# A change to a kernel

A Trainium2 kernel in Tile for eight cores. Each change is traced through the code before it is run; then its result is given, and at the end why.

## The inputs

From the reference program:

~~~python
D_MODEL = 2048
BATCH = 1
SEQ = 256
DEPTH = 1
H_A = 8
KV_A = 2
HPG_A = H_A // KV_A
HD_A = 128
L_CMP = 32
STRIDE_CMP = 16
L_SEL = 64
N_SEL = 8
WIN_A = 512
H_B = 8
KV_B = 2
HPG_B = H_B // KV_B
HD_B = 64
WIN_B = 128
H_C = 4
HD_C = 128
BLK_C = 256
TOPK_C = 3
Q_BLOCK = 128
GATHER_CHUNK = 64
N_GROUPS = 4
EXP_PER_GROUP = 8
N_EXPERTS = N_GROUPS * EXP_PER_GROUP
D_EXPERT = 256
TOPK_EXPERT = 2
LN_EPS = 1e-5
NEG_INF = -1e30
Q_A_W = H_A * HD_A
KV_A_W = 3 * 2 * KV_A * HD_A
GATE_A_W = 3 * H_A
Q_B_W = H_B * HD_B
KV_B_W = KV_B * HD_B
C_W = H_C * HD_C
MERGE_W = 3 * D_MODEL
IN_WIDTHS = (Q_A_W, KV_A_W, GATE_A_W, Q_B_W, KV_B_W, KV_B_W, C_W, C_W, C_W, MERGE_W)
D_IN = sum(IN_WIDTHS)
kernel_name = 'hybrid_nsa_swa_moba_hmoe'
~~~

The reference program's inputs, by name, type and shape, before any split over the cores:

~~~text
x: bfloat16 [1, 256, 2048]
w_in: bfloat16 [1, 2048, 11032]
nsa_cmp_pos: bfloat16 [1, 2, 32, 128]
nsa_cmp_w: bfloat16 [1, 2, 32, 128, 128]
sink_b: bfloat16 [1, 8]
w_br_a: bfloat16 [1, 1024, 2048]
w_br_b: bfloat16 [1, 512, 2048]
w_br_c: bfloat16 [1, 512, 2048]
w_out: bfloat16 [1, 2048, 2048]
ln1_g: bfloat16 [1, 2048]
ln1_b: bfloat16 [1, 2048]
w_group: bfloat16 [1, 2048, 4]
b_group: bfloat16 [1, 4]
w_router: bfloat16 [1, 2048, 32]
b_router: bfloat16 [1, 32]
w_gate: bfloat16 [1, 32, 2048, 256]
w_up: bfloat16 [1, 32, 2048, 256]
w_down: bfloat16 [1, 32, 256, 2048]
ln2_g: bfloat16 [1, 2048]
ln2_b: bfloat16 [1, 2048]
~~~

## The kernel

This version passes the check below. Parts that the changes do not touch are left out, as marked.

~~~python
import contextlib
import numpy as np
import ml_dtypes
from concourse import mybir
import concourse.bass as bass
BF = mybir.dt.bfloat16
F32 = mybir.dt.float32
ACT = mybir.ActivationFunctionType
ALU = mybir.AluOpType
AX = mybir.AxisListType
ds = bass.ds
CORES = ("core_a", "core_b", "hbm")
G8 = [list(range(8))]
ALPHA = 2.0 ** 0.25
EPS = 1e-5
NEG = -1e30
CAP = 64
WBUFS = 12
INF = 4
BIAS_W = 128 + 256 + 15 + 15 + 256 + 256
def input_shard_spec():
    return {
        "w_br_a": (None, None, CORES),
        "w_br_b": (None, None, CORES),
        "w_br_c": (None, None, CORES),
        "w_out": (None, CORES, None),
        "w_gate": (None, CORES, None, None),
        "w_up": (None, CORES, None, None),
        "w_down": (None, CORES, None, None),
    }
def _bias_table():
    out = np.zeros((8, 128, BIAS_W), np.float32)
    t0 = np.arange(128)[:, None]
    t1 = t0 + 128
    s = np.arange(256)[None, :]
    cpos = 16 * np.arange(15)[None, :] + 31
    for h in range(8):
        a = 2.0 ** -(h + 1)
        c = 2.0 ** (-2.0 * ((h // 2) + 1))
        tq = t0 + 128 * (h % 2)
        parts = [
# ... lines 42 to 48 left out
        out[h] = np.concatenate(parts, 1)
    return out.astype(ml_dtypes.bfloat16)
def _const_table():
    i = np.arange(128)
    r, c = i[:, None], i[None, :]
    return np.concatenate(
        [np.eye(128), np.tile(np.repeat(np.arange(CAP), 4)[None, :], (128, 1)), (r < c % 32) & (r < 32), (r < 32) & (c >= 0), r == c // 32], 1
    ).astype(np.float32).astype(ml_dtypes.bfloat16)
def _f32_table():
    i = np.arange(128)
    same = (i[:, None] % 32 == i[None, :] % 32) / 2048.0
    return np.concatenate([np.eye(128), same], 1).astype(np.float32)
def _index_table():
    out = np.zeros((8, 16), np.int32)
    out[:, 0] = [1536, 1792, 2048, 2304, 1024, 1280, 768, 3096]
    out[:, 1] = [2584, 2968, 0, 384, 3352, 3736, 4120, 4504]
    out[:, 2] = [2 + 16, 2 + 16, 2 + 16, 3 + 16, 3 + 16, 3 + 16, 12, 13]
    for pid in range(8):
        for r in range(8):
            m3 = 3 if pid in (2, 3) else 0
            out[pid, 3 + r] = ((pid + r // 2) & (3 - m3)) + (m3 & (r % 3))
    return out
def _scale_table():
    out = np.ones((8, 128, 8), np.float32)
    a, b = 128.0 ** -0.5, 0.125
    for core, scales in {6: {0: a, 1: a}, 0: {2: b, 3: b, 4: b}, 1: {2: b}, 2: {2: a, 3: a, 4: a}, 3: {2: a, 3: a, 4: a},
                         4: {2: a, 3: a, 4: a}, 5: {2: a}}.items():
        for j, v in scales.items():
            out[core, :, j] = v
    out[:, :, 5] = np.arange(128) >= 31
    return out
def kernel(tc, ins, outs):
    nc = tc.nc
    SYNC = mybir.DependencyInfo(mybir.DependencyClass.Sync, mybir.DependencyReason.DATA)
# ... lines 83 to 87 left out
    with contextlib.ExitStack() as es:
        wp = es.enter_context(tc.sbuf_pool(name="wp", bufs=WBUFS))
        one = es.enter_context(tc.sbuf_pool(name="one", bufs=1))
        psp = es.enter_context(tc.psum_pool(name="psp", bufs=8))
        def bank(name, shape, dt=F32):
            return psp.tile(shape, dt, name=name, tag="bank")
        def wtile(name, shape):
            return wp.tile(shape, BF, name=name, tag="w")
        stream = []
        tiny = []
        def wload(out, in_, inflight=3):
            if tiny:
                tload(*tiny.pop(0))
            d = nc.sync.dma_start(out=out, in_=in_)
            if len(stream) >= inflight:
                tc.add_manual_dep(d.ins, stream[-inflight].ins.name, SYNC, reason="pace")
            stream.append(d)
            return d
        def sload(out, in_):
            nc.scalar.dma_start(out=out, in_=in_)
        def tload(out, in_):
            nc.sync.dma_start(out=out, in_=in_)
        xn = one.tile([128, 2, 2048], BF, name="xn", tag="N")
        xv = ins["x"][0].rearrange("(c p) d -> p c d", p=128)
        cb = one.tile([128, 512 + 4 * CAP], BF, name="cb")
        sload(cb[:, 0:128], cb_d[:, 0:128])
        for c in range(2):
            for hb in range(2):
                sload(xn[:, c, hb * 1024:hb * 1024 + 1024], xv[:, c, hb * 1024:hb * 1024 + 1024])
        idb, iot = cb[:, 0:128], cb[:, 128:128 + 4 * CAP]
        tri, ones, selq = [cb[:, 128 + 4 * CAP + i * 128:256 + 4 * CAP + i * 128] for i in range(3)]
        sc = one.tile([128, 8], F32, name="sc")
        class Regs:
            def __init__(self, eng):
                self.pid = eng.partition_id()
                self.made = {}
            def __getattr__(self, k):
                if k not in self.made:
                    sa, pid = nc.s_assert_within, self.pid
                    self.made[k] = {
                        "grp": lambda: sa(pid >> 2, 0, 1),
                        "hlf": lambda: sa(pid >> 1, 0, 3),
                        "par": lambda: sa(pid & 1, 0, 1),
                        "six": lambda: sa((self.hlf + 1) >> 2, 0, 1),
                        "two": lambda: sa((self.hlf + 3) >> 2, 0, 1),
                        "mid": lambda: sa((self.hlf & 1) - self.six, 0, 1),
                        "third": lambda: sa((pid * 11) >> 5, 0, 2),
                    }[k]()
                return self.made[k]
        def late_sc():
            nc.scalar.dma_start(out=sc[:], in_=sc_d[ds(Regs(nc.scalar).pid, 1), :, :].rearrange("a p f -> p (a f)"))
        rok = sc[:, 5:6]
        def table(eng, pid_, col, lo, hi):
            return eng.value_load(tab_d[ds(pid_, 1), col:col + 1], min_val=lo, max_val=hi)
        rs = Regs(nc.sync)
        pid = rs.pid
# ... lines 144 to 150 left out
        for q in range(2):
            t = wtile(f"wib{q}", [128, 8, 384])
            for hf in range(2):
                kk = 8 * q + 4 * hf
                wload(t[:, 4 * hf:4 * hf + 4], wv[:, kk:kk + 4, ds(col_b, 384)], INF)
            wib.append(t)
        cw = one.tile([128, 2, 4, 128], BF, name="cw", tag="s4")
        for kv in range(2):
            wload(cw[:, kv], ins["nsa_cmp_w"][0, kv].rearrange("l d e -> d l e")[:, ds(pid * 4, 4), :], INF)
        cp8 = one.tile([8, 128], BF, name="cp8")
        for kv in range(2):
            tload(cp8[kv * 4:kv * 4 + 4, :], ins["nsa_cmp_pos"][0, kv][ds(pid * 4, 4), :])
        def wquarter(t, v, n=16):
            for q in range(0, n, 4):
                wload(t[:, q:q + 4], v[:, q:q + 4], INF)
        wmg = []
        def load_mg(i):
            t = wtile(f"wmg{i}", [128, 16, 256])
            for q in range(0, 16, 4):
                wload(t[:, q:q + 4], wv[:, q:q + 4, ds(4888 + i * 2048 + pid * 256, 256)], INF)
            wmg.append(t)
        load_mg(0)
        bias = one.tile([128, BIAS_W], BF, name="bias", tag="s6")
# ... lines 174 to 177 left out
        wga = one.tile([128, 16, 24], BF, name="wga")
        wload(wga[:], wv[:, :, 2560:2584], INF)
        snk = one.tile([128, 8], BF, name="snk")
        tload(snk[:], ins["sink_b"][0:1, :].partition_broadcast(128))
        tload(cb[:, 128:], cb_d[:, 128:])
        xo = one.tile([128, 512], BF, name="xo")
        lnr = one.tile([4, 4, 512], BF, name="lnr", tag="s7")
        rb = one.tile([128, 36], BF, name="rb")
        for q in range(4):
            tiny.append((xo[32 * q:32 * q + 32, :], ins["x"][0][ds(pid * 32, 32), q * 512:(q + 1) * 512]))
        for i, nm in enumerate(("ln1_g", "ln1_b", "ln2_g", "ln2_b")):
# ... lines 189 to 197 left out
        wbc = one.tile([128, 4, 256], BF, name="wbc")
# ... lines 199 to 201 left out
        for hf in range(4):
            wload(wo[:, hf // 2, hf % 2 * 1024:hf % 2 * 1024 + 1024], wov[:, hf // 2, hf % 2 * 1024:hf % 2 * 1024 + 1024], INF)
        cf = one.tile([128, 256], F32, name="cf")
        wload(cf[:], cf_d[:, :], INF)
        idf, blk = cf[:, 0:128], cf[:, 128:256]
        wrf = one.tile([128, 8, 2, 32], BF, name="wrf")
        wload(wrf[:], ins["w_router"][0].rearrange("(c p j) e -> p c j e", p=128, j=2), INF)
        wgf = one.tile([128, 8, 2, 4], BF, name="wgf")
        wload(wgf[:], ins["w_group"][0].rearrange("(c p j) e -> p c j e", p=128, j=2), INF)
        wg, wu, wd = [None] * 4, [None] * 4, [None] * 4
# ... lines 212 to 224 left out
        es.enter_context(tc.manual_schedule(engines={mybir.EngineType.PE, mybir.EngineType.Activation,
                                                     mybir.EngineType.DVE, mybir.EngineType.Pool}))
        wrm = one.tile([128, 512], BF, name="wrm", tag="th0")
        nc.vector.memset(wrm[:], 0.0)
        def warm(n, after=None):
            pw_ = bank("pwarm", [128, 512])
            for _ in range(n):
                nc.tensor.matmul(pw_[:], lhsT=wrm[:, 0:128], rhs=wrm[:], start=True, stop=True)
# ... lines 233 to 237 left out
        xT = one.tile([128, 16, 256], BF, name="xT", tag="X")
# ... lines 239 to 249 left out
        zs = one.tile([128, 6, 256], BF, name="zs", tag="s5")
        nc.gpsimd.memset(zs[:, 5:6], 0.0)
        zb = one.tile([128, 8, 256], BF, name="zb", tag="zb")
        om = one.tile([128, 640], BF, name="om")
        nc.gpsimd.memset(om[64:128, 384:640], 0.0)
        onef = one.tile([128, 128], F32, name="onef")
        nc.gpsimd.memset(onef[:], 1.0)
        mhalf = one.tile([128, 1], F32, name="mhalf")
        nc.gpsimd.memset(mhalf[:], -0.5)
        zr = one.tile([128, 24, 256], BF, name="zr", tag="Z")
        zra, zrb = zr[:, 0:16].rearrange("p (r a) t -> p r a t", a=2), zr[:, 16:24]
        cva = one.tile([128, 8, 62], F32, name="cva", tag="s8")
        tg = one.tile([128, 3, 2, 256], BF, name="tg")
        pgs = [None] * 3
        gate_work = [(i, m, q) for i in range(3) for m in range(2) for q in range(2)]
        def merge_gates(n):
            for _ in range(n):
                i, m, q = gate_work.pop(0)
                if q == 0:
                    pgs[i] = bank("pg", [128, 256])
                for k in range(8 * q, 8 * q + 8):
                    nc.tensor.matmul(pgs[i][:], lhsT=wmg[i][:, k, m * 128:(m + 1) * 128], rhs=xT[:, k, :],
                                     start=(k == 0), stop=(k == 15))
                if q == 1:
                    nc.scalar.activation(tg[:, i, m], pgs[i][:], ACT.Tanh, scale=0.5)
        def zdyn(b, t0=0, n=256):
            tt = slice(t0, t0 + n) if isinstance(t0, int) else ds(t0, n)
            return zr[:, ds(b, 1), tt].rearrange("p a t -> p (a t)")
        with tc.collective(replica_groups=G8, shared_outs=[zr[:], cva[:]], sems=3) as cc:
# ... lines 279 to 303 left out
            cpT = one.tile([128, 8], BF, name="cpT")
# ... lines 305 to 315 left out
            cvs = one.tile([128, 62], F32, name="cvs")
            nc.vector.tensor_copy(cvs[:], pcv[:].rearrange("p a b -> p (a b)"))
            inc3 = cc.remote_dma_broadcast_einops(cva[:], cvs[:], remote_sem=cc.sems[2], repeat="R p f -> S p R f")
            vn = one.tile([128, 4, 2, 128], BF, name="vn", tag="s3")
# ... lines 320 to 330 left out
            kbt = one.tile([64, 256], BF, name="kbt")
# ... lines 332 to 335 left out
        nmx = one.tile([128, 9], F32, name="nmx")
        sm = one.tile([128, 9], F32, name="sm")
        rr = one.tile([128, 9], F32, name="rr")
        widths = [15, 128, 128, 15, 256, 256, 128, 256, 256]
        pb = [one.tile([128, w], BF, name=f"pb{u}") for u, w in enumerate(widths)]
        def pu(u):
            return pb[u][:]
        def logits(ps, b, q, k):
            nc.tensor.matmul(ps, lhsT=idb, rhs=b, start=True, stop=False)
            nc.tensor.matmul(ps, lhsT=q, rhs=k, start=False, stop=True)
        def softmax(u, src):
            nc.scalar.activation(pu(u), src, ACT.Exp, bias=nmx[:, u:u + 1], accum_out=sm[:, u:u + 1])
        def finish(us, gate=None, step=1):
            sl = slice(us[0], us[-1] + 1, step)
            nc.vector.reciprocal(rr[:, sl], sm[:, sl])
            if gate is not None:
                nc.vector.tensor_tensor(rr[:, sl], rr[:, sl], gate, op=ALU.mult)
            for u in us:
                nc.vector.tensor_scalar(pu(u), pu(u), rr[:, u:u + 1], None, op0=ALU.mult)
        def negmax(sl, src):
            nc.vector.tensor_reduce(nmx[:, sl], src, axis=AX.X, op=ALU.max, negate=True)
        pT = one.tile([128, 11, 128], BF, name="pT", tag="s2")
        tu = [(4, 0), (4, 1), (5, 0), (5, 1), (1, 0), (2, 0), (8, 0), (8, 1), (6, 0), (7, 0), (7, 1)]
        idx = {ub: n for n, ub in enumerate(tu)}
        def transposes(lo, hi, eng):
            pt = bank("ptr", [128, hi - lo, 128], BF)
            for n in range(lo, hi):
                u, kk = tu[n]
                nc.tensor.transpose(pt[:, n - lo, :], pu(u)[:, kk * 128:(kk + 1) * 128], idb)
            eng(pT[:, lo:hi], pt[:])
        q0, q1 = zdyn(i_qa, 0, 128), zdyn(i_qa, 128, 128)
# ... lines 367 to 369 left out
        logits(s1[:, 1, :], b_n1, q1, k1)
        negmax(slice(4, 6), s1[:])
        s0 = bank("s0", [128, 2, 128])
        logits(s0[:, 0, :], b_n0, q0, zdyn(rt.grp, 0, 128))
        logits(s0[:, 1, :], b_n0, q0, zdyn(rt.grp + 4, 0, 128))
        nc.tensor.matmul(pqb[:, 0], lhsT=cb[:, ds(rt.par * 64, 64)], rhs=zdyn(rt.six + 16), start=True, stop=True)
        softmax(4, s1[:, 0, :])
        softmax(5, s1[:, 1, :])
        negmax(slice(1, 3), s0[:])
        softmax(1, s0[:, 0, :])
        softmax(2, s0[:, 1, :])
        cvr = one.tile([128, 2, 31], F32, name="cvr")
        nc.vector.tensor_reduce(cvr[:].rearrange("p a b -> p (a b)"), cva[:].rearrange("p r f -> p f r"), axis=AX.X, op=ALU.add)
        kvcT = one.tile([128, 2, 15], BF, name="kvcT")
        for kv in range(2):
            nc.vector.tensor_scalar(kvcT[:, kv, :], cvr[:, kv, ds(rv.grp * 15, 15)], cvr[:, kv, 30:31], None, op0=ALU.add)
        skf = one.tile([128, 2], F32, name="skf")
        nc.vector.tensor_scalar(skf[:, 0:1], snk[:, ds(rv.pid, 1)], 1.0, None, op0=ALU.mult)
        nc.vector.tensor_scalar(skf[:, 1:2], skf[:, 0:1], -1.0, None, op0=ALU.mult)
        pvc = bank("pvc", [15, 128], BF)
        nc.tensor.transpose(pvc[:], kvcT[:, 1, :], idb)
        vcn = one.tile([15, 128], BF, name="vcn")
        nc.scalar.copy(vcn[:], pvc[:])
        s4 = bank("s4", [128, 2, 16])
        logits(s4[:, 0, 0:15], b_c[0], q0, kvcT[:, 0, :])
        logits(s4[:, 1, 0:15], b_c[1], q1, kvcT[:, 0, :])
        negmax(slice(0, 4, 3), s4[:, :, 0:15])
        softmax(0, s4[:, 0, 0:15])
        softmax(3, s4[:, 1, 0:15])
        qb = one.tile([64, 256], BF, name="qb")
        nc.vector.tensor_copy(qb[:], pqb[:, 0])
        s3 = bank("s3", [128, 256])
        logits(s3[:], b_cc, zdyn(rt.six + 20, nc.s_assert_within(rt.par * 128, 0, 128), 128), zdyn(rt.grp + 21))
        s2 = bank("s2", [128, 384])
        logits(s2[:, 0:128], b_n0, qb[:, 0:128], kbt[:, 0:128])
# ... lines 405 to 410 left out
        ga = one.tile([128, 2, 24], F32, name="ga")
        nc.scalar.activation(ga[:], pga[:], ACT.Tanh, scale=0.5)
        gs = one.tile([128, 2, 3], F32, name="gs")
        nc.vector.tensor_scalar(gs[:], ga[:, :, ds(rv.pid * 3, 3)], 0.5, 0.5, op0=ALU.mult, op1=ALU.add)
        nc.vector.tensor_tensor(gs[:, 0, 0:1], gs[:, 0, 0:1], rok, op=ALU.mult)
        finish((4, 5), gs[:, 1, 1:3])
        for kk in range(2):
            nc.tensor.transpose(pvt[:, 2, kk, :], zdyn(rt.two + 22, kk * 128, 128), idb)
        negmax(slice(8, 9), s3[:])
        softmax(8, s3[:])
        finish((1, 2), gs[:, 0, 1:3])
        finish((0, 3), gs[:, :, 0], 3)
        merge_gates(1)
        negmax(slice(6, 7), s2[:, 0:128])
        negmax(slice(7, 8), s2[:, 128:384])
        nc.vector.tensor_scalar(nmx[:, 6:8], nmx[:, 6:8], skf[:, 1:2], None, op0=ALU.min)
        softmax(6, s2[:, 0:128])
        softmax(7, s2[:, 128:384])
        transposes(0, 6, nc.vector.tensor_copy)
        pt3 = bank("pt3", [15, 2, 128], BF)
        nc.tensor.transpose(pt3[:, 0, :], pu(0), idb)
        nc.tensor.transpose(pt3[:, 1, :], pu(3), idb)
        pcT = one.tile([15, 2, 128], BF, name="pcT")
        nc.vector.tensor_copy(pcT[:], pt3[:])
        esk = one.tile([128, 2], F32, name="esk")
# ... lines 436 to 438 left out
        for c in range(2):
# ... lines 440 to 444 left out
            for n, (l, r) in enumerate(mm):
                nc.tensor.matmul(po[:, c * 128:(c + 1) * 128], lhsT=l, rhs=r, start=(n == 0), stop=(n == len(mm) - 1))
        nc.vector.tensor_copy(om[:, 0:256], po[:])
        nc.vector.tensor_copy(vn[:, 2], pvt[:, 2])
        nc.vector.tensor_tensor(sm[:, 6:8], sm[:, 6:8], esk[:], op=ALU.add)
        finish((6, 7, 8))
        merge_gates(1)
        transposes(6, 11, nc.scalar.copy)
        oall = one.tile([128, 8, 640], BF, name="oall", tag="R1")
        with tc.collective(replica_groups=G8, shared_outs=[oall[:]], sems=2) as cc:
            inc2 = cc.remote_dma_broadcast_einops(oall[:, :, 0:256], om[:, 0:256], remote_sem=cc.sems[1], repeat="R p f -> S p R f")
            poc = bank("poc", [128, 128])
            for kk in range(2):
                nc.tensor.matmul(poc[:], lhsT=vn[:, 2, kk, :], rhs=pT[:, idx[(8, kk)], :], start=(kk == 0), stop=(kk == 1))
            nc.vector.tensor_copy(om[:, 256:384], poc[:])
            pob = bank("pob", [64, 256])
            nc.tensor.matmul(pob[:, 0:128], lhsT=vn[:, 3, 0, 0:64], rhs=pT[:, idx[(6, 0)], :], start=True, stop=True)
            for kk in range(2):
                nc.tensor.matmul(pob[:, 128:256], lhsT=vn[:, 3, kk, 0:64], rhs=pT[:, idx[(7, kk)], :], start=(kk == 0), stop=(kk == 1))
            nc.scalar.copy(om[0:64, 384:640], pob[:])
            inc = cc.remote_dma_broadcast_einops(oall[:, :, 256:640], om[:, 256:640], remote_sem=cc.sems[0], repeat="R p f -> S p R f")
            merge_gates(len(gate_work))
            lnq = one.tile([128, 4, 512], BF, name="lnq", tag="s8b")
            for i in range(4):
                pln = bank("pln", [128, 512])
                nc.tensor.matmul(pln[:], lhsT=selq[0:4, :], rhs=lnr[:, i], start=True, stop=True)
                nc.vector.tensor_copy(lnq[:, i], pln[:])
            pgb = bank("pgb", [128, 2, 4, 128], BF)
            for i in range(2):
                lv = lnq[:, i].rearrange("p (h f j) -> p h j f", h=2, j=2)
                for h in range(2):
                    for j in range(2):
                        nc.tensor.transpose(pgb[:, i, 2 * h + j, :], lv[:, h, j], idb)
            gbf = one.tile([128, 2, 4, 4], F32, name="gbf")
            nc.vector.tensor_copy(gbf[:].rearrange("p i q a -> p i a q"), pgb[:, :, :, 0:128:32])
            gw = one.tile([128, 16, 36], F32, name="gw")
            cpr = one.tile([128, 2, 36], F32, name="cpr")
            bw = one.tile([128, 16, 36], F32, name="bw", tag="s2")
            for i, t in ((0, gw), (1, bw)):
                gb_ = gbf[:, i].rearrange("p q a -> p (q a)").unsqueeze(2)
                nc.gpsimd.tensor_tensor(t[:, :, 0:4], wgf[:].rearrange("p c j e -> p (c j) e"), gb_.to_broadcast([128, 16, 4]), op=ALU.mult)
                nc.gpsimd.tensor_tensor(t[:, :, 4:36], wrf[:].rearrange("p c j e -> p (c j) e"), gb_.to_broadcast([128, 16, 32]), op=ALU.mult)
            xres = one.tile([128, 2, 256], F32, name="xres", tag="s1")
            nc.vector.tensor_scalar(xres[:].rearrange("p h f -> p (h f)"), xo[:], ALPHA, None, op0=ALU.mult)
            cc.wait_inc(cc.sems[1], inc2, acquire=[oall[:, :, 0:256]])
            cc.wait_inc(cc.sems[0], inc, acquire=[oall[:, :, 256:640]])
        mg = one.tile([128, 2, 256], BF, name="mg")
        for m in range(2):
            cs = slice(m * 128, (m + 1) * 128)
            mu = one.tile([128, 3, 256], F32, name=f"mu{m}", tag=("mu", "zb")[m])
            for br in (0, 1, 2):
                pbr = bank("pbr", [128, 256])
                if br == 0:
                    mm = [(wba[:, h, cs], oall[:, h, 0:256]) for h in range(8)]
                elif br == 1:
                    mm = [(wbb[:, h, cs], oall[0:64, h, 384:640]) for h in range(8)]
                else:
                    mm = [(wbc[:, j, cs], oall[:, 2 * j:2 * j + 2, 256:384]) for j in range(4)]
                for n, (l, r) in enumerate(mm):
                    nc.tensor.matmul(pbr[:], lhsT=l, rhs=r, start=(n == 0), stop=(n == len(mm) - 1))
                nc.vector.scalar_tensor_tensor(mu[:, br], tg[:, br, m], 1.0, pbr[:], op0=ALU.add, op1=ALU.mult)
                if br == 1:
                    nc.gpsimd.tensor_tensor(mu[:, 0], mu[:, 0], mu[:, 1], op=ALU.add)
            nc.vector.tensor_tensor(mg[:, m], mu[:, 0], mu[:, 2], op=ALU.add)
        def partial_half(nm, ysrc, h, lhs, rhs, early=False):
            pps_ = [bank(nm, [128, 2, 256]) for _ in range(4)]
            def mms(s2_, a, m):
                for q in range(4):
                    nc.tensor.matmul(pps_[s2_][32 * q:32 * q + 32, a], lhsT=lhs(m, 2 * s2_ + a), rhs=rhs(m, q, h),
                                     start=(m == 0), stop=(m == 1))
            if early:
                for s2_ in range(4):
                    mms(s2_, 0, 0)
            for s2_ in range(4):
                if not early:
                    mms(s2_, 0, 0)
                mms(s2_, 0, 1)
                mms(s2_, 1, 0)
                mms(s2_, 1, 1)
                if s2_ % 2:
                    nc.scalar.copy(ysrc[:, h, 2 * s2_:2 * s2_ + 2], pps_[s2_][:])
                else:
                    nc.vector.tensor_copy(ysrc[:, h, 2 * s2_:2 * s2_ + 2], pps_[s2_][:])
        def send_half(cc, ysrc, ydst, h):
            return cc.remote_dma_broadcast_einops(ydst[:, h], ysrc[:, h], remote_sem=cc.sems[h], rearrange="R p S f -> S p R f")
        sq = one.tile([128, 256], F32, name="sq")
        def sum_half(nm, ydst, h):
            pys = bank(nm + "s", [128, 256])
            for r in range(8):
                nc.tensor.matmul(pys[:], lhsT=idb, rhs=ydst[:, h, r], start=(r == 0), stop=(r == 7))
            return pys
        def moment_half(pst, st, h):
            nc.tensor.matmul(pst[:], lhsT=blk, rhs=st[:, h], start=(h == 0), stop=(h == 1))
        def moments(nm, pst):
            nmean = one.tile([128, 1], F32, name=nm + "nmean")
            nc.vector.tensor_scalar(nmean[:], pst[:, 0:1], -1.0, None, op0=ALU.mult)
            var = one.tile([128, 1], F32, name=nm + "var")
            nc.vector.scalar_tensor_tensor(var[:], nmean[:], pst[:, 0:1], pst[:, 1:2], op0=ALU.mult, op1=ALU.add)
            nc.vector.tensor_scalar(var[:], var[:], 0.0, EPS, op0=ALU.max, op1=ALU.add)
            rstd = one.tile([128, 1], F32, name=nm + "rstd")
            nc.gpsimd.tensor_tensor(rstd[:], var[:], mhalf[:], op=ALU.pow)
            return nmean[:], rstd
        y1 = one.tile([128, 2, 8, 256], BF, name="y1", tag="N")
        ya1 = one.tile([128, 2, 8, 256], BF, name="ya1", tag="R2")
        with tc.collective(replica_groups=G8, shared_outs=[ya1[:]], sems=2) as cc:
            incs = []
            for h in range(2):
                partial_half("pw", y1, h, lambda m, s_: mg[:, m, 32 * s_:32 * s_ + 32],
                             lambda m, q, h: wo[:, m, q * 512 + h * 256:q * 512 + h * 256 + 256], h == 0)
                incs.append(send_half(cc, y1, ya1, h))
            for i, t in ((0, gw), (1, bw)):
                nc.vector.tensor_reduce(cpr[:, i], t[:].rearrange("p c e -> p e c"), axis=AX.X, op=ALU.add)
            pcs = bank("pcs", [128, 72])
            nc.tensor.matmul(pcs[:], lhsT=onef[:], rhs=cpr[:].rearrange("p a b -> p (a b)"), start=True, stop=True)
            csum = one.tile([128, 36], F32, name="csum")
            nc.vector.tensor_scalar(csum[:], pcs[:, 0:36], 1.0 / 2048, None, op0=ALU.mult)
            crow = one.tile([128, 36], F32, name="crow")
            nc.vector.tensor_tensor(crow[:], pcs[:, 36:72], rb[:], op=ALU.add)
            for h in range(2):
                cc.wait_inc(cc.sems[h], incs[h], acquire=[ya1[:, h]])
        z1 = one.tile([128, 2, 256], F32, name="z1", tag="s3")
        zg = one.tile([128, 2, 256], F32, name="zg", tag="s5")
        zT = one.tile([128, 2, 2, 128], F32, name="zT", tag="s2")
        st1 = one.tile([128, 2, 2], F32, name="st1")
        plg = bank("plg", [128, 36])
        def z_half(h, pys):
            nc.vector.scalar_tensor_tensor(z1[:, h], pys[:], 0.5, xres[:, h], op0=ALU.mult, op1=ALU.add,
                                           accum_out=st1[:, h, 0:1])
            nc.scalar.activation(sq[:], z1[:, h], ACT.Square, accum_out=st1[:, h, 1:2])
            nc.gpsimd.tensor_tensor(zg[:, h], z1[:, h], lnq[:, 0, h * 256:(h + 1) * 256], op=ALU.mult)
        def zt_half(h):
            pzt = bank("pzt", [128, 2, 128])
            zv = z1[:, h].rearrange("p (f j) -> p j f", j=2)
            for j in range(2):
                nc.tensor.transpose(pzt[:, j, :], zv[:, j], idf)
            nc.vector.tensor_copy(zT[:, h], pzt[:])
        def logit_half(h):
            for j in range(2):
                for q in range(4):
                    nc.tensor.matmul(plg[32 * q:32 * q + 32, :], lhsT=zT[:, h, j, 32 * q:32 * q + 32], rhs=gw[:, 4 * q + 2 * h + j, :],
                                     start=(h == 0 and j == 0), stop=(h == 1 and j == 1))
# ... lines 586 to 596 left out
        slg = one.tile([128, 36], F32, name="slg")
        nc.scalar.copy(slg[:], plg[:])
        plt = bank("plt", [128, 36])
        nc.tensor.matmul(plt[:], lhsT=blk, rhs=slg[:], start=True, stop=True)
        def bc(ap, n):
            return ap.unsqueeze(len(ap.shape)).to_broadcast(list(ap.shape) + [n])
        def small(nm, w, dt=F32):
            return one.tile([128, w], dt, name=nm)
        x1b = one.tile([128, 2, 256], BF, name="x1b", tag="x1b")
        t1 = one.tile([128, 2, 256], F32, name="t1", tag="s4")
        xall = one.tile([128, 2, 8, 256], BF, name="xall", tag="R1")
        cwr = one.tile([128, 8, 32], BF, name="cwr")
        x1f = one.tile([128, 2, 256], F32, name="x1f", tag="s1")
        with tc.collective(replica_groups=G8, shared_outs=[xall[:], cwr[:]], sems=3) as cc:
            incs = []
            def centre(h, gain, zg_, t_, nm_):
                nc.vector.scalar_tensor_tensor(t_[:, h], gain[:, h * 256:h * 256 + 256], nm_, zg_[:, h], op0=ALU.mult, op1=ALU.add)
            for h in range(2):
                centre(h, lnq[:, 0], zg, t1, nmean)
            for h in range(2):
                nc.vector.scalar_tensor_tensor(x1b[:, h], t1[:, h], rstd[:], lnq[:, 1, h * 256:h * 256 + 256], op0=ALU.mult, op1=ALU.add)
                incs.append(cc.remote_dma_broadcast_einops(xall[:, h], x1b[:, h], remote_sem=cc.sems[h], repeat="R p f -> S p R f"))
            tl, lg = small("tl", 36), small("lg", 36)
            nc.vector.scalar_tensor_tensor(tl[:], csum[:], nmean, plt[:], op0=ALU.mult, op1=ALU.add)
            rs2k = small("rs2k", 1)
            nc.vector.tensor_scalar(rs2k[:], rstd[:], 2048.0, None, op0=ALU.mult)
            nc.vector.scalar_tensor_tensor(lg[:], tl[:], rs2k[:], crow[:], op0=ALU.mult, op1=ALU.add)
            ngm = small("ngm", 1)
            nc.vector.tensor_reduce(ngm[:], lg[:, 0:4], axis=AX.X, op=ALU.max, negate=True)
            eg, sge = small("eg", 4), small("sge", 1)
            nc.scalar.activation(eg[:], lg[:, 0:4], ACT.Exp, bias=ngm[:], accum_out=sge[:])
            pen, el = small("pen", 4), small("el", 32)
            nc.vector.tensor_scalar(pen[:], lg[:, 0:4], ngm[:], 0.0, op0=ALU.add, op1=ALU.is_lt)
            nc.vector.scalar_tensor_tensor(el[:].rearrange("p (g e) -> p g e", g=4), bc(pen[:], 8), NEG,
                                           lg[:, 4:36].rearrange("p (g e) -> p g e", g=4), op0=ALU.mult, op1=ALU.add)
            m8 = small("m8", 8)
            nc.vector.max(m8[:], el[:])
            dl, td, rg, w1, w2 = [small(n_, 1) for n_ in ("dl", "td", "rg", "w1", "w2")]
            nc.vector.tensor_tensor(dl[:], m8[:, 1:2], m8[:, 0:1], op=ALU.subtract)
            nc.scalar.activation(td[:], dl[:], ACT.Tanh, scale=0.5)
            nc.vector.reciprocal(rg[:], sge[:])
            nc.vector.tensor_scalar(rg[:], rg[:], 0.25, None, op0=ALU.mult)
            nc.vector.tensor_scalar(w2[:], td[:], rg[:], rg[:], op0=ALU.mult, op1=ALU.add)
            nc.vector.scalar_tensor_tensor(w1[:], rg[:], 2.0, w2[:], op0=ALU.mult, op1=ALU.subtract)
            c1, c2 = small("c1", 32), small("c2", 32)
            nc.vector.tensor_scalar(c2[:], el[:], m8[:, 1:2], w2[:], op0=ALU.is_equal, op1=ALU.mult)
            nc.vector.tensor_scalar(c1[:], el[:], m8[:, 0:1], w1[:], op0=ALU.is_equal, op1=ALU.mult)
            cwm = small("cwm", 32, BF)
            nc.vector.tensor_tensor(cwm[:], c1[:], c2[:], op=ALU.max)
            inc3 = cc.remote_dma_broadcast_einops(cwr[:], cwm[:], remote_sem=cc.sems[2], repeat="R p f -> S p R f")
            for h in range(2):
                nc.vector.scalar_tensor_tensor(x1f[:, h], t1[:, h], rstd[:], lnq[:, 1, h * 256:h * 256 + 256], op0=ALU.mult, op1=ALU.add)
            for h in range(2):
                cc.wait_inc(cc.sems[h], incs[h], acquire=[xall[:, h]])
            cc.wait_inc(cc.sems[2], inc3, acquire=[cwr[:]])
        warm(18)
        cw4 = one.tile([128, 8, 4], BF, name="cw4")
        nc.vector.tensor_copy(cw4[:], cwr[:, :, ds(rv.pid * 4, 4)])
        sel = one.tile([128, 8, 4], BF, name="sel")
        nc.vector.tensor_scalar(sel[:], cw4[:], 0.0, None, op0=ALU.is_gt)
        pps = bank("pps", [128, 8, 4])
        nc.tensor.matmul(pps[:], lhsT=tri, rhs=sel[:], start=True, stop=False)
        for s_ in range(7):
            nc.tensor.matmul(pps[:, s_ + 1:], lhsT=ones, rhs=sel[:, s_:s_ + 1].to_broadcast([128, 7 - s_, 4]), start=False, stop=(s_ == 6))
        pos = one.tile([128, 8, 4], F32, name="pos")
        nc.vector.tensor_scalar(pos[:], sel[:], -4096.0, 4096.0, op0=ALU.mult, op1=ALU.add)
        posb = one.tile([128, 8, 4], BF, name="posb")
        nc.vector.tensor_tensor(posb[:], pos[:], pps[:], op=ALU.add)
        gt = one.tile([128, 8, CAP, 4], BF, name="gt", tag="s7")
        iot4 = iot.rearrange("p (c e) -> p c e", e=4)
        for hf in range(2):
            ss = slice(4 * hf, 4 * hf + 4)
            nc.vector.tensor_tensor(gt[:, ss], iot4.unsqueeze(1).to_broadcast([128, 4, CAP, 4]),
                                    posb[:, ss].unsqueeze(2).to_broadcast([128, 4, CAP, 4]), op=ALU.is_equal)
        gwt = one.tile([32, 8, 4, CAP], BF, name="gwt", tag="zb")
        nc.gpsimd.tensor_tensor(gwt[:].rearrange("p s e c -> p s c e"), gt[0:32],
                                cw4[0:32].unsqueeze(2).to_broadcast([32, 8, CAP, 4]), op=ALU.mult)
        xg = one.tile([128, 16, 4 * CAP], BF, name="xg", tag="X")
        for h in range(2):
            pxg = [bank(f"pxg{q}", [128, 2, 4 * CAP]) for q in range(4)]
            for j in range(2):
                for s_ in range(8):
                    for q in range(4):
                        nc.tensor.matmul(pxg[q][:, j], lhsT=xall[32 * q:32 * q + 32, h, s_, j * 128:(j + 1) * 128],
                                         rhs=gt[32 * q:32 * q + 32, s_].rearrange("p c e -> p (c e)"), start=(s_ == 0), stop=(s_ == 7))
            for q in range(4):
                dst = xg[:, 4 * q + 2 * h:4 * q + 2 * h + 2].rearrange("p k (e c) -> p k e c", e=4)
                src = pxg[q][:].rearrange("p k (c e) -> p k e c", e=4)
                if q % 2:
                    nc.scalar.copy(dst, src)
                else:
                    nc.vector.tensor_copy(dst, src)
        yg = one.tile([128, 2, 2, 4, 256], BF, name="yg", tag="N")
        aT = [None] * 4
        korder = [4 * q + 2 * h + j for h in range(2) for q in range(4) for j in range(2)]
        def gate_up(e):
            ph = bank("ph", [128, 4, CAP])
            for fb in range(4):
                w = wg[e] if fb < 2 else wu[e]
                for n, k in enumerate(korder):
                    nc.tensor.matmul(ph[:, fb], lhsT=w[:, k, (fb % 2) * 128:(fb % 2 + 1) * 128],
                                     rhs=xg[:, k, e * CAP:(e + 1) * CAP], start=(n == 0), stop=(n == 15))
            th = one.tile([128, 2, CAP], F32, name=f"th{e}", tag=f"th{e % 2}")
            nc.scalar.activation(th[:], ph[:, 0:2], ACT.Tanh, scale=0.5)
            sg = one.tile([128, 2, CAP], F32, name=f"sg{e}", tag=f"sg{e % 2}")
            nc.vector.scalar_tensor_tensor(sg[:], th[:], 1.0, ph[:, 0:2], op0=ALU.add, op1=ALU.mult)
            aT[e] = one.tile([128, 2, CAP], BF, name=f"aT{e}")
            nc.vector.tensor_tensor(aT[e][:], sg[:], ph[:, 2:4], op=ALU.mult)
        def down(pr, h):
            for q2 in range(2):
                pd = bank("pd", [128, 2, 256])
                for a in range(2):
                    for f in range(2):
                        for i in range(2):
                            e = 2 * pr + i
                            nc.tensor.matmul(pd[64 * i:64 * i + 64, a], lhsT=aT[e][:, f, :], rhs=wd[e][:, f, 2 * q2 + a, h],
                                             start=(f == 0), stop=(f == 1))
                dst = yg[:, pr, h, 2 * q2:2 * q2 + 2]
                if q2 % 2:
                    nc.scalar.copy(dst, pd[:])
                else:
                    nc.vector.tensor_copy(dst, pd[:])
        gate_up(0)
        pgT = bank("pgT", [128, 2, 8, 32], BF)
        for pr in range(2):
            for s_ in range(8):
                nc.tensor.transpose(pgT[:, pr, s_, :], gwt[:, s_, 2 * pr:2 * pr + 2, :].rearrange("p e s -> p (e s)"), idb[0:32, 0:32])
        gT = one.tile([128, 2, 8, 32], BF, name="gT")
        nc.scalar.copy(gT[:], pgT[:])
        for e in range(1, 4):
            gate_up(e)
        y2 = one.tile([128, 2, 8, 256], BF, name="y2", tag="Z")
        ya2 = one.tile([128, 2, 8, 256], BF, name="ya2", tag="R2")
        def scatter(h):
            partial_half("pyc", y2, h, lambda pr, s_: gT[:, pr, s_, :], lambda pr, q, h: yg[:, pr, h, q])
        with tc.collective(replica_groups=G8, shared_outs=[ya2[:]], sems=2) as cc:
            down(0, 0)
            down(1, 0)
            down(0, 1)
            scatter(0)
            inc = send_half(cc, y2, ya2, 0)
            down(1, 1)
            scatter(1)
            inc2 = send_half(cc, y2, ya2, 1)
            cc.wait_inc(cc.sems[0], inc, acquire=[ya2[:, 0]])
            cc.wait_inc(cc.sems[1], inc2, acquire=[ya2[:, 1]])
        z2 = one.tile([128, 2, 256], F32, name="z2", tag="s3")
        z2g = one.tile([128, 2, 256], F32, name="z2g", tag="s5")
        st2 = one.tile([128, 2, 2], F32, name="st2")
        for h in range(2):
            pys = sum_half("l2", ya2, h)
            nc.vector.scalar_tensor_tensor(z2[:, h], x1f[:, h], ALPHA, pys[:], op0=ALU.mult, op1=ALU.add, accum_out=st2[:, h, 0:1])
            nc.scalar.activation(sq[:], z2[:, h], ACT.Square, accum_out=st2[:, h, 1:2])
            nc.gpsimd.tensor_tensor(z2g[:, h], z2[:, h], lnq[:, 2, h * 256:(h + 1) * 256], op=ALU.mult)
            if h == 0:
                pst2 = bank("l2p", [128, 2])
            moment_half(pst2, st2, h)
        nmean2, rstd2 = moments("l2", pst2)
        ob = one.tile([128, 2, 256], BF, name="ob", tag="x1b")
        t2 = one.tile([128, 2, 256], F32, name="t2", tag="s4")
        oa = one.tile([128, 2, 8, 256], BF, name="oa", tag="R1")
        with tc.collective(replica_groups=G8, shared_outs=[oa[:]], sems=2) as cc:
            incs = []
            for h in range(2):
                centre(h, lnq[:, 2], z2g, t2, nmean2)
            for h in range(2):
                nc.vector.scalar_tensor_tensor(ob[:, h], t2[:, h], rstd2[:], lnq[:, 3, h * 256:h * 256 + 256], op0=ALU.mult, op1=ALU.add)
                incs.append(cc.remote_dma_broadcast_einops(oa[:, h], ob[:, h], remote_sem=cc.sems[h], repeat="R p f -> S p R f"))
            for h in range(2):
                cc.wait_inc(cc.sems[h], incs[h], acquire=[oa[:, h]])
        for h in range(2):
            for q in range(4):
                eng = nc.sync if q % 2 == 0 else nc.scalar
                c0 = q * 512 + h * 256
                eng.dma_start(out=outs[0][0][:, c0:c0 + 256].rearrange("(s t) f -> t s f", s=8), in_=oa[32 * q:32 * q + 32, h])
~~~

## The check

Each version is built for the chip and then run in the instruction-level simulator with its race detector on. The run must end, and the outputs must be finite and agree with the reference within bounds. A version can fail by a data race, a semaphore race, a deadlock, NaN or inf, wrong values, a read of memory that it has not written, or a refusal by the build. The simulator fills memory that was never written with NaN and refuses most reads of bytes that still belong to an earlier tile. Tile gives a tile its slot at its first write; tiles of one tag take their slots in the order in which the code first writes them, while other ready work may be reordered; a deadlock over slots is found when the kernel is built.

## Change 1, to the kernel above

~~~diff
--- before.py
+++ after.py
@@ -17,6 +17,7 @@
 CAP = 64
 WBUFS = 12
 INF = 4
+ENGS = [mybir.EngineType.PE, mybir.EngineType.Activation, mybir.EngineType.DVE, mybir.EngineType.Pool]
 BIAS_W = 128 + 256 + 15 + 15 + 256 + 256
 def input_shard_spec():
     return {
@@ -506,7 +507,7 @@
                 if br == 1:
                     nc.gpsimd.tensor_tensor(mu[:, 0], mu[:, 0], mu[:, 1], op=ALU.add)
             nc.vector.tensor_tensor(mg[:, m], mu[:, 0], mu[:, 2], op=ALU.add)
-        def partial_half(nm, ysrc, h, lhs, rhs, early=False):
+        def partial_half(nm, ysrc, h, lhs, rhs, early=False, add=False):
             pps_ = [bank(nm, [128, 2, 256]) for _ in range(4)]
             def mms(s2_, a, m):
                 for q in range(4):
@@ -521,10 +522,13 @@
                 mms(s2_, 0, 1)
                 mms(s2_, 1, 0)
                 mms(s2_, 1, 1)
-                if s2_ % 2:
-                    nc.scalar.copy(ysrc[:, h, 2 * s2_:2 * s2_ + 2], pps_[s2_][:])
+                dst = ysrc[:, h, 2 * s2_:2 * s2_ + 2]
+                if add:
+                    nc.vector.tensor_tensor(dst, dst, pps_[s2_][:], op=ALU.add)
+                elif s2_ % 2:
+                    nc.scalar.copy(dst, pps_[s2_][:])
                 else:
-                    nc.vector.tensor_copy(ysrc[:, h, 2 * s2_:2 * s2_ + 2], pps_[s2_][:])
+                    nc.vector.tensor_copy(dst, pps_[s2_][:])
         def send_half(cc, ysrc, ydst, h):
             return cc.remote_dma_broadcast_einops(ydst[:, h], ysrc[:, h], remote_sem=cc.sems[h], rearrange="R p S f -> S p R f")
         sq = one.tile([128, 256], F32, name="sq")
@@ -662,34 +666,47 @@
         nc.vector.tensor_scalar(pos[:], sel[:], -4096.0, 4096.0, op0=ALU.mult, op1=ALU.add)
         posb = one.tile([128, 8, 4], BF, name="posb")
         nc.vector.tensor_tensor(posb[:], pos[:], pps[:], op=ALU.add)
-        gt = one.tile([128, 8, CAP, 4], BF, name="gt", tag="s7")
         iot4 = iot.rearrange("p (c e) -> p c e", e=4)
-        for hf in range(2):
-            ss = slice(4 * hf, 4 * hf + 4)
-            nc.vector.tensor_tensor(gt[:, ss], iot4.unsqueeze(1).to_broadcast([128, 4, CAP, 4]),
-                                    posb[:, ss].unsqueeze(2).to_broadcast([128, 4, CAP, 4]), op=ALU.is_equal)
-        gwt = one.tile([32, 8, 4, CAP], BF, name="gwt", tag="zb")
-        nc.gpsimd.tensor_tensor(gwt[:].rearrange("p s e c -> p s c e"), gt[0:32],
-                                cw4[0:32].unsqueeze(2).to_broadcast([32, 8, CAP, 4]), op=ALU.mult)
-        xg = one.tile([128, 16, 4 * CAP], BF, name="xg", tag="X")
-        for h in range(2):
-            pxg = [bank(f"pxg{q}", [128, 2, 4 * CAP]) for q in range(4)]
-            for j in range(2):
-                for s_ in range(8):
-                    for q in range(4):
-                        nc.tensor.matmul(pxg[q][:, j], lhsT=xall[32 * q:32 * q + 32, h, s_, j * 128:(j + 1) * 128],
-                                         rhs=gt[32 * q:32 * q + 32, s_].rearrange("p c e -> p (c e)"), start=(s_ == 0), stop=(s_ == 7))
-            for q in range(4):
-                dst = xg[:, 4 * q + 2 * h:4 * q + 2 * h + 2].rearrange("p k (e c) -> p k e c", e=4)
-                src = pxg[q][:].rearrange("p k (c e) -> p k e c", e=4)
-                if q % 2:
-                    nc.scalar.copy(dst, src)
-                else:
-                    nc.vector.tensor_copy(dst, src)
+        def slots(posb_):
+            gt = one.tile([128, 8, CAP, 4], BF, name="gt", tag="s7")
+            for hf in range(2):
+                ss = slice(4 * hf, 4 * hf + 4)
+                nc.vector.tensor_tensor(gt[:, ss], iot4.unsqueeze(1).to_broadcast([128, 4, CAP, 4]),
+                                        posb_[:, ss].unsqueeze(2).to_broadcast([128, 4, CAP, 4]), op=ALU.is_equal)
+            gwt = one.tile([32, 8, 4, CAP], BF, name="gwt", tag="zb")
+            nc.gpsimd.tensor_tensor(gwt[:].rearrange("p s e c -> p s c e"), gt[0:32],
+                                    cw4[0:32].unsqueeze(2).to_broadcast([32, 8, CAP, 4]), op=ALU.mult)
+            return gt, gwt
+        def gather(gt):
+            xg = one.tile([128, 16, 4 * CAP], BF, name="xg", tag="X")
+            for h in range(2):
+                pxg = [bank(f"pxg{q}", [128, 2, 4 * CAP]) for q in range(4)]
+                for j in range(2):
+                    for s_ in range(8):
+                        for q in range(4):
+                            nc.tensor.matmul(pxg[q][:, j], lhsT=xall[32 * q:32 * q + 32, h, s_, j * 128:(j + 1) * 128],
+                                             rhs=gt[32 * q:32 * q + 32, s_].rearrange("p c e -> p (c e)"), start=(s_ == 0), stop=(s_ == 7))
+                for q in range(4):
+                    dst = xg[:, 4 * q + 2 * h:4 * q + 2 * h + 2].rearrange("p k (e c) -> p k e c", e=4)
+                    src = pxg[q][:].rearrange("p k (c e) -> p k e c", e=4)
+                    if q % 2:
+                        nc.scalar.copy(dst, src)
+                    else:
+                        nc.vector.tensor_copy(dst, src)
+            return xg
+        gt, gwt = slots(posb)
+        pct = bank("pct", [128, 4])
+        for s_ in range(8):
+            nc.tensor.matmul(pct[:], lhsT=ones, rhs=sel[:, s_], start=(s_ == 0), stop=(s_ == 7))
+        most = one.tile([128, 1], F32, name="most")
+        nc.vector.tensor_reduce(most[:], pct[:], axis=AX.X, op=ALU.max)
+        mosti = one.tile([128, 1], mybir.dt.int32, name="mosti")
+        nc.vector.tensor_copy(mosti[:], most[:])
+        xg = gather(gt)
         yg = one.tile([128, 2, 2, 4, 256], BF, name="yg", tag="N")
-        aT = [None] * 4
+        aT = one.tile([128, 4, 2, CAP], BF, name="aT")
         korder = [4 * q + 2 * h + j for h in range(2) for q in range(4) for j in range(2)]
-        def gate_up(e):
+        def gate_up(e, xg, a_):
             ph = bank("ph", [128, 4, CAP])
             for fb in range(4):
                 w = wg[e] if fb < 2 else wu[e]
@@ -700,43 +717,62 @@
             nc.scalar.activation(th[:], ph[:, 0:2], ACT.Tanh, scale=0.5)
             sg = one.tile([128, 2, CAP], F32, name=f"sg{e}", tag=f"sg{e % 2}")
             nc.vector.scalar_tensor_tensor(sg[:], th[:], 1.0, ph[:, 0:2], op0=ALU.add, op1=ALU.mult)
-            aT[e] = one.tile([128, 2, CAP], BF, name=f"aT{e}")
-            nc.vector.tensor_tensor(aT[e][:], sg[:], ph[:, 2:4], op=ALU.mult)
-        def down(pr, h):
+            nc.vector.tensor_tensor(a_, sg[:], ph[:, 2:4], op=ALU.mult)
+        def down(pr, h, aT, dst):
             for q2 in range(2):
                 pd = bank("pd", [128, 2, 256])
                 for a in range(2):
                     for f in range(2):
                         for i in range(2):
                             e = 2 * pr + i
-                            nc.tensor.matmul(pd[64 * i:64 * i + 64, a], lhsT=aT[e][:, f, :], rhs=wd[e][:, f, 2 * q2 + a, h],
+                            nc.tensor.matmul(pd[64 * i:64 * i + 64, a], lhsT=aT[:, e, f, :], rhs=wd[e][:, f, 2 * q2 + a, h],
                                              start=(f == 0), stop=(f == 1))
-                dst = yg[:, pr, h, 2 * q2:2 * q2 + 2]
                 if q2 % 2:
-                    nc.scalar.copy(dst, pd[:])
+                    nc.scalar.copy(dst[:, 2 * q2:2 * q2 + 2], pd[:])
                 else:
-                    nc.vector.tensor_copy(dst, pd[:])
-        gate_up(0)
-        pgT = bank("pgT", [128, 2, 8, 32], BF)
-        for pr in range(2):
-            for s_ in range(8):
-                nc.tensor.transpose(pgT[:, pr, s_, :], gwt[:, s_, 2 * pr:2 * pr + 2, :].rearrange("p e s -> p (e s)"), idb[0:32, 0:32])
-        gT = one.tile([128, 2, 8, 32], BF, name="gT")
-        nc.scalar.copy(gT[:], pgT[:])
+                    nc.vector.tensor_copy(dst[:, 2 * q2:2 * q2 + 2], pd[:])
+        def slots_t(gwt, tag=None):
+            pgT = bank("pgT", [128, 2, 8, 32], BF)
+            for pr in range(2):
+                for s_ in range(8):
+                    nc.tensor.transpose(pgT[:, pr, s_, :], gwt[:, s_, 2 * pr:2 * pr + 2, :].rearrange("p e s -> p (e s)"), idb[0:32, 0:32])
+            gT = one.tile([128, 2, 8, 32], BF, name="gT", tag=tag or "gT")
+            nc.scalar.copy(gT[:], pgT[:])
+            return gT
+        gate_up(0, xg, aT[:, 0])
+        gT = slots_t(gwt)
         for e in range(1, 4):
-            gate_up(e)
+            gate_up(e, xg, aT[:, e])
         y2 = one.tile([128, 2, 8, 256], BF, name="y2", tag="Z")
         ya2 = one.tile([128, 2, 8, 256], BF, name="ya2", tag="R2")
         def scatter(h):
             partial_half("pyc", y2, h, lambda pr, s_: gT[:, pr, s_, :], lambda pr, q, h: yg[:, pr, h, q])
+        def overflow(h):
+            with tc.If(nmost > CAP):
+                for p in range(1, 256 // CAP):
+                    posx = one.tile([128, 8, 4], BF, name="posx", tag="posx")
+                    nc.vector.tensor_scalar(posx[:], posb[:], -float(CAP * p), None, op0=ALU.add)
+                    gt_, gwt_ = slots(posx)
+                    xg_ = gather(gt_)
+                    gT_ = slots_t(gwt_, "s5")
+                    a_ = one.tile([128, 4, 2, CAP], BF, name="ax", tag="om")
+                    for e in range(4):
+                        gate_up(e, xg_, a_[:, e])
+                    yx = [one.tile([128, 4, 256], BF, name=f"yx{pr}", tag=("s3", "s4")[pr]) for pr in range(2)]
+                    for pr in range(2):
+                        down(pr, h, a_, yx[pr])
+                    partial_half("pyx", y2, h, lambda pr, s_: gT_[:, pr, s_, :], lambda pr, q, h: yx[pr][:, q], add=True)
         with tc.collective(replica_groups=G8, shared_outs=[ya2[:]], sems=2) as cc:
-            down(0, 0)
-            down(1, 0)
-            down(0, 1)
+            down(0, 0, aT, yg[:, 0, 0])
+            down(1, 0, aT, yg[:, 1, 0])
+            down(0, 1, aT, yg[:, 0, 1])
             scatter(0)
+            nmost = nc.values_load(mosti[0:1, 0:1], engines=ENGS, min_val=0, max_val=256)
+            overflow(0)
             inc = send_half(cc, y2, ya2, 0)
-            down(1, 1)
+            down(1, 1, aT, yg[:, 1, 1])
             scatter(1)
+            overflow(1)
             inc2 = send_half(cc, y2, ya2, 1)
             cc.wait_inc(cc.sems[0], inc, acquire=[ya2[:, 0]])
             cc.wait_inc(cc.sems[1], inc2, acquire=[ya2[:, 1]])
~~~

### Trace

1. The hunks, in order.
- A new constant `ENGS`: PE, Activation, DVE, Pool.
- `partial_half` gains `add`. With it, the evacuation becomes `tensor_tensor(dst, dst, pps_[s2_][:], add)` on `ysrc`.
- `gt`/`gwt` (tags s7, zb) and `xg` (tag X) move into `slots` and `gather`. New: bank `pct` [128,4], `most` F32, `mosti` int32.
- `aT` becomes one tile [128,4,2,64] in place of four. `gate_up`, `down` and `slots_t` take their operands as arguments.
- `overflow(h)`: a `tc.If(nmost > CAP)` holding three passes that use tags posx, s7, zb, X, s5, om, s3, s4, th*, sg* and bank.
- The last collective calls `values_load` once and `overflow` twice, before each half's send.

2. `partial_half`. Existing callers pass `add=False`, so s2_ = 0, 2 go to the vector copy and 1, 3 to the scalar copy, on the same slices as before. With `add`, one input is SBUF bf16, one is PSUM fp32 and the output is SBUF bf16. The Trainium skill's PSUM page allows a VectorE instruction one PSUM tensor input, and there is exactly one here. Does `dst` hold data before the first add? `scatter(0)` precedes `overflow(0)`. Its s2_ = 0..3 write y2[:,0] slices 0:2, 2:4, 4:6 and 6:8, which is all eight. `scatter(1)` does the same for half 1. Closed.

3. `slots`. The normal call passes `posb` and builds `gt` [128,8,64,4] from the same halves 0:4 and 4:8. `posb_[:, ss]` works on a tile. `gwt` reads `gt[0:32]` on Pool as before. `gather` keeps its h, j, s_, q loops and returns `xg`. Nothing in the ordinary path reads a different buffer.

4. The count. `ones` is `(r < 32) & (c >= 0)`, so `lhsT=ones` sums the first 32 partitions of `sel[:, s_]`, a [128,4] slice. Trips s_ = 0 (start) through 7 (stop) form one group of 4 columns in its own bank, and all 128 output partitions are written. The total per expert is at most 8*32 = 256, exact in fp32. `most` is therefore in 0..256, which matches `max_val=256`. `mosti` is written by `tensor_copy` from fp32 to int32 with an integral value. The reduction output is F32, so no low-precision accumulation arises.

5. Could `pct` block PE or DVE? In code order DVE does both `gt` halves, then `most`, then `mosti`, then the xg copies. PE does `pps`, then `pct`, then the gather. PE needs only `sel` for `pct`, and DVE then needs only `pct`. The tag "bank" has 8 slots; here pps, pct and four pxg are at most 6 before pps is released by `posb`. The second h asks for four more: slots 7 and 8, then those freed by pps and pct, whose readers precede the gather. No cycle.

6. The ordinary expert path. `aT[:, e]` is [128,2,64], the shape of `sg` and `ph[:, 2:4]`. In `down`, `aT[:, e, f, :]` is [128,64] and the output is `pd[64*i:64*i+64, a]`. Destinations are `yg[:, 0, 0]`, `yg[:, 1, 0]`, `yg[:, 0, 1]`, `yg[:, 1, 1]`, each [128,4,256], and `dst[:, 2*q2:2*q2+2]` gives the former slice. `aT` is 4*2*64*2 = 1024 bytes, the former sum. `gT` with `tag=None` becomes tag "gT". All four experts write `aT` before `down(0, 0)` reads it. New space is `posx` 64 bytes and two one-word tiles, so growth is small.

7. Arithmetic in the overflow passes. `256 // CAP` is 4, so p = 1, 2, 3 subtract 64, 128, 192. A selected token has `posb` in 0..255, exact in bf16; subtracting gives integers from -192 to 191, also exact. An unselected token sits at 4096 or above, and after subtraction at 3904 or more, so it never equals 0..63. Each token with position in [64p, 64p+63] matches one slot in pass p and none in the others. Capacity 64*4 = 256 covers every token.

8. Slot sizes of the borrowed tags. s5: `zs` is 6*256*2 = 3072 bytes, `gT_` needs 1024. om: `om` is 1280, `ax` needs 1024. s3 and s4: `z1` and `t1` are 2048, each `yx` needs 4*256*2 = 2048. s7, zb and X carry the same shapes as the ordinary call. None grows.

9. Are the borrowed tags dead at that point?
- `zg` (s5) and `t1` (s4) end with `centre` and the `x1f` line, before the gather.
- `z1` (s3) ends with the layer-norm half, and `om` ends with its two broadcasts.
- The normal `gwt` ends at `slots_t(gwt)`, and the normal `xg` at `gate_up(3, ...)`.
- Between the two overflow calls, `down(1, 1, aT, ...)` and `scatter(1)` read `aT`, `yg` and `gT`, under tags aT, N and gT, which `overflow(0)` never takes.
- `z2`, `z2g` and `t2` claim s3, s5 and s4 after `overflow(1)` in code order.

Each tag's order of first writes follows the code, so no owner waits for a later one.

10. Tiles whose lives lengthen. `xall` (R1) is now read up to `overflow(1)`; the next R1 owner is `oa`, declared afterwards and written only in a later collective. `wg`, `wu`, `wd` are also read later. Does anything need their slots? No printed `wtile` call follows the expert phase; the lines that allocate them are left out, so their count is not settled here. `cw4`, `iot` and `posb` are never reallocated in the printed lines.

11. Inside one pass. `ax` gets e = 0..3 before `down(0, h, a_, yx[0])`. With q2 = 0 and 1, rows 0:2 and 2:4 of each `yx` are written, and the `rhs` lambda reads `yx[pr][:, q]`, q = 0..3. `gT_` is [128,2,8,32], matching `lhs`. Four "pyx" banks are held at once, fewer than 8. A later pass reclaims X, s7, zb after the readers of the pass before it.

12. The condition. `nmost` is loaded on the four `ENGS`. Are all engines inside the `If` covered? Matmul and transpose are PE, copies and Tanh are Activation, vector work is DVE, and the `gwt_` product is Pool. No DMA is issued inside, so SP needs no branch of its own from these lines. `mosti[0:1, 0:1]` is written before the load. `values_load` sits at the first overflow, ahead of both uses.

13. Collective order. `overflow(0)` precedes `send_half(..., 0)` and `overflow(1)` precedes `send_half(..., 1)`. The sends stay outside the conditional, so every core issues the same two broadcasts, and `cc.sems[0]` and `cc.sems[1]` see the same increments whichever way each core branches. A core that takes the branch only delays its peers. Its work waits on nothing remote, so no cross-core cycle forms. `overflow(1)` writes y2[:,1] while half 0 may still be in flight, which is a disjoint range.

14. Weighing. No printed line gives a wrong value, an unwritten read or a slot cycle. With 256 tokens choosing 2 of 32 experts the mean load is 16, so the branch would rarely be taken; both ways give a complete `y2`. The riskiest new access is the in-place add into `y2` inside the conditional, closed by `scatter(h)` before it and `send_half` after it. What remains is whether the builder accepts a conditional inside a manually scheduled collective; a refusal there is the main alternative. The forecast is that the version passes.

Verdict before the run: it passes the check (chance of passing: 66 in 100).

### Result

The version passed the check.

## Why change 1 passed

A near version deadlocked:

~~~text
concourse.bass_interp.DeadlockException: Deadlock detected!
Tile aT2_2287 (needed by I-1904, BassTileConditionalBlock from kernel.py::753) is waiting for a slot of tag 'aT2' (without tag= or offset=, a tile's tag is its name) of pool 'one' (bufs=1); all of that tag's slots are held by aT2_1682.
If the tiles on a line above must be live at the same time, raise bufs= for their tag or give some of them another tag.
Core 0, ins I-3612, InstRemoteDMABroadcastHostgenTriggerAnt from kernel.py::533 deadlocked waiting for instruction I-3577, InstTensorTensor from kernel.py::527 to complete in instruction I-3612
[cut]
~~~

From that version to this one:

~~~diff
--- before.py
+++ after.py
@@ -705,7 +705,7 @@
         xg = gather(gt)
         yg = one.tile([128, 2, 2, 4, 256], BF, name="yg", tag="N")
-        aT = [None] * 4
+        aT = one.tile([128, 4, 2, CAP], BF, name="aT")
         korder = [4 * q + 2 * h + j for h in range(2) for q in range(4) for j in range(2)]
-        def gate_up(e, xg):
+        def gate_up(e, xg, a_):
             ph = bank("ph", [128, 4, CAP])
             for fb in range(4):
@@ -718,7 +718,5 @@
             sg = one.tile([128, 2, CAP], F32, name=f"sg{e}", tag=f"sg{e % 2}")
             nc.vector.scalar_tensor_tensor(sg[:], th[:], 1.0, ph[:, 0:2], op0=ALU.add, op1=ALU.mult)
-            a_ = one.tile([128, 2, CAP], BF, name=f"aT{e}")
-            nc.vector.tensor_tensor(a_[:], sg[:], ph[:, 2:4], op=ALU.mult)
-            return a_
+            nc.vector.tensor_tensor(a_, sg[:], ph[:, 2:4], op=ALU.mult)
         def down(pr, h, aT, dst):
             for q2 in range(2):
@@ -728,5 +726,5 @@
                         for i in range(2):
                             e = 2 * pr + i
-                            nc.tensor.matmul(pd[64 * i:64 * i + 64, a], lhsT=aT[e][:, f, :], rhs=wd[e][:, f, 2 * q2 + a, h],
+                            nc.tensor.matmul(pd[64 * i:64 * i + 64, a], lhsT=aT[:, e, f, :], rhs=wd[e][:, f, 2 * q2 + a, h],
                                              start=(f == 0), stop=(f == 1))
                 if q2 % 2:
@@ -742,8 +740,8 @@
             nc.scalar.copy(gT[:], pgT[:])
             return gT
-        aT[0] = gate_up(0, xg)
+        gate_up(0, xg, aT[:, 0])
         gT = slots_t(gwt)
         for e in range(1, 4):
-            aT[e] = gate_up(e, xg)
+            gate_up(e, xg, aT[:, e])
         y2 = one.tile([128, 2, 8, 256], BF, name="y2", tag="Z")
         ya2 = one.tile([128, 2, 8, 256], BF, name="ya2", tag="R2")
@@ -758,5 +756,7 @@
                     xg_ = gather(gt_)
                     gT_ = slots_t(gwt_, "s5")
-                    a_ = [gate_up(e, xg_) for e in range(4)]
+                    a_ = one.tile([128, 4, 2, CAP], BF, name="ax", tag="om")
+                    for e in range(4):
+                        gate_up(e, xg_, a_[:, e])
                     yx = [one.tile([128, 4, 256], BF, name=f"yx{pr}", tag=("s3", "s4")[pr]) for pr in range(2)]
                     for pr in range(2):
~~~

The easiest place to break was the slot of the expert activations inside the `If`. `overflow(0)` runs before `down(1, 1, aT, yg[:, 1, 1])`, which still reads the ordinary activations of experts 2 and 3. Pool `one` has `bufs=1`.

In the near version `gate_up` itself made `a_ = one.tile([128, 2, CAP], BF, name=f"aT{e}")`, so the overflow call asked for tag `aT2` while the ordinary tile held it. The message says exactly this: `aT2_2287`, needed by the `BassTileConditionalBlock`, waits for the slot held by `aT2_1682`. The holder is released only after `down(1, 1, ...)`, which comes behind the conditional in the code's order; the conditional is scheduled as one unit and cannot start. The waiting broadcast trigger in the message is likely the half-0 send, held up by the add of `partial_half`.

Here the ordinary tile is `aT = one.tile([128, 4, 2, CAP], BF, name="aT")`, and the overflow writes `a_ = one.tile([128, 4, 2, CAP], BF, name="ax", tag="om")`. The last readers of `om` are the attention broadcasts, finished long before, so the conditional gets its slot. The rule, one holder per tag at `bufs=1`, comes from the message.

On a chip. No chip run of this version is shown, and a pass in the simulator leaves that open.

The trace in hindsight. Step 9 decided it: `aT`, `yg` and `gT` are read between the overflow calls "under tags aT, N and gT, which `overflow(0)` never takes". Step 8 gave the sizes: `ax` 1024 bytes in `om`'s 1280.

Step 1 is false in "The last collective": the calls stand in the collective over `ya2`, and the one over `oa` comes after it. Step 5's "at most 6 before pps is released by `posb`" is a loose bound, not a false one: the gather reads `gt`, which is made from `posb`, so of those six only `pps` and `pct` can be held before `posb` has read `pps`. Its conclusion of no cycle stands.

The result settles step 14's doubt about a conditional inside a manually scheduled collective: it builds. Step 10 left the `wg`, `wu`, `wd` allocation open, as those lines are left out; the pass shows no slot fault there. Whether the check's run took the overflow branch is not printed.

To carry over, when a helper that allocates named tiles is called again inside a conditional from a `bufs=1` pool, list for each tag the reads of the earlier tile that the code places after the conditional; any such read on an engine that the conditional uses and `manual_schedule` orders, as PE here, keeps its place behind the conditional and makes the slot wait a cycle.
